# A change to a kernel

A Trainium2 kernel in Tile. Each change is traced through the code before it is run; then its result is given, and at the end why.

## The inputs

From the reference program:

~~~python
D_MODEL = 1024
BATCH = 1
SEQ = 1024
DEPTH = 1
N_MEM = 256
D_MIX = D_MODEL
DN_HEADS = 4
DN_HEAD_DIM = 128
DN_WIDTH = DN_HEADS * DN_HEAD_DIM
CONV_WIDTH = 4
CHUNK = 64
S5_WIDTH = D_MIX - DN_WIDTH
S5_CH_PER_GROUP = 16
S5_GROUPS = S5_WIDTH // S5_CH_PER_GROUP
S5_STATE = 64
X_HEADS = 4
X_HEAD_DIM = D_MODEL // X_HEADS
D_FF = -(-8 * D_MODEL // (3 * 256)) * 256
EPS = 1e-6
OFF_Q = 0
OFF_K = OFF_Q + DN_WIDTH
OFF_V = OFF_K + DN_WIDTH
OFF_Z = OFF_V + DN_WIDTH
OFF_A = OFF_Z + DN_WIDTH
OFF_B = OFF_A + DN_HEADS
OFF_U = OFF_B + DN_HEADS
D_IN = OFF_U + S5_WIDTH
kernel_name = "hymba_deltanet_s5_memxattn_block"
~~~

## The kernel

This version passes the check below. Parts that the changes do not touch are left out, as marked.

~~~python
import math
from contextlib import ExitStack
import numpy as np
import concourse.bass as bass
import concourse.tile as tile
from concourse import mybir
F32 = mybir.dt.float32
F32R = mybir.dt.float32r
I32 = mybir.dt.int32
AF = mybir.ActivationFunctionType
ALU = mybir.AluOpType
AX = mybir.AxisListType
PSUM = bass.MemoryType.PSUM
DRAM = bass.MemoryType.DRAM
P = 128
NT = 1024
HT = 512
KD = 8
NMEM = 256
NFF = 22
EPS = 1e-6
MAGIC = 12582912.0
FF_CHUNKS = [(0, 4), (4, 4), (8, 4), (12, 4), (16, 4), (20, 2)]
C_ID, C_UT, C_DELTA, C_BD, C_LV = 0, 128, 256, 272, 400
C_END = 528
def _consts():
    c = np.zeros((P, C_END), np.float32)
    i = np.arange(P)
    r, k = i[:, None] // 16, i[None, :] // 16
    c[:, C_ID:C_ID + P] = np.eye(P)
    c[:, C_UT:C_UT + P] = (i[None, :] >= i[:, None])
    c[:, C_DELTA:C_DELTA + 16] = (i[:, None] % 16 == np.arange(16)[None, :])
    c[:, C_BD:C_BD + P] = r == k
    c[:, C_LV:C_LV + P] = (k % 2 == 1) & (r == k - 1)
    return c
class Kernel:
    def __init__(self, tc, I, out):
        self.tc, self.nc, self.I, self.out = tc, tc.nc, I, out
        nc = self.nc
        self.v, self.a, self.g, self.te = nc.vector, nc.scalar, nc.gpsimd, nc.tensor
    def load(self, out, in_):
        self.nc.sync.dma_start(out=out, in_=in_)
    def store(self, out, in_):
        self.nc.gpsimd.dma_start(out=out, in_=in_)
    def split(self, src, hi, lo, scale=None, eng=None):
        if scale is None:
            self.a.activation(out=hi, in_=src, func=AF.Copy)
            (eng or self.v).tensor_tensor(out=lo, in0=src, in1=hi.bitcast(F32), op=ALU.subtract)
        else:
            self.a.activation(out=hi, in_=src, func=AF.Copy, scale=scale)
            self.v.scalar_tensor_tensor(out=lo, in0=src, scalar=scale, in1=hi.bitcast(F32), op0=ALU.mult, op1=ALU.subtract)
    def weight(self, src, n, m, eng=None):
        raw = self.wp.tile([P, n, m], F32, name="wraw", bufs=2)
        self.load(raw, src)
        hi = self.wp.tile([P, n, m], F32R, name="whi")
        lo = self.wp.tile([P, n, m], F32R, name="wlo")
        self.split(raw, hi, lo, None, eng)
        return hi, lo
    def mm3(self, ps, wh, wl, xh, xl, first, last):
        mm = self.te.matmul
        mm(ps, wh, xh, start=first, stop=False)
        mm(ps, wh, xl, start=False, stop=False)
        mm(ps, wl, xh, start=False, stop=last)
    def rsqrt(self, y, x, w):
        v = self.v
        v.tensor_scalar(out=y.bitcast(I32), in0=x.bitcast(I32), scalar1=-0.5, scalar2=float(0x5f3759df), op0=ALU.mult, op1=ALU.add)
        for _ in range(3):
            v.tensor_tensor(out=w, in0=y, in1=y, op=ALU.mult)
            v.scalar_tensor_tensor(out=w, in0=w, scalar=-0.5, in1=x, op0=ALU.mult, op1=ALU.mult)
            v.scalar_tensor_tensor(out=y, in0=w, scalar=1.5, in1=y, op0=ALU.add, op1=ALU.mult)
    def cmul(self, eng, orr, oi, ar, ai, br, bi, t1, t2):
        tt = eng.tensor_tensor
        tt(out=t1, in0=ar, in1=br, op=ALU.mult)
        tt(out=t2, in0=ai, in1=bi, op=ALU.mult)
        tt(out=orr, in0=t1, in1=t2, op=ALU.subtract)
        tt(out=t1, in0=ar, in1=bi, op=ALU.mult)
        tt(out=t2, in0=ai, in1=br, op=ALU.mult)
        tt(out=oi, in0=t1, in1=t2, op=ALU.add)
# ... lines 79 to 92 left out
    def colsum(self, ps, srcs):
        for i, x in enumerate(srcs):
            self.te.matmul(ps[:, 64 * i:64 * i + 64], x, self.ones, start=True, stop=True)
        return ps[:, 0:64 * len(srcs)].rearrange("p (t n) -> p t n", n=64)[:, :, 0]
    def rstd(self, acc, nt, name, psum=None):
        ps = psum or self.pa.tile([P, HT], F32, name="aux")
        o = self.colsum(ps, [acc[:, t * P:(t + 1) * P] for t in range(nt)])
        ms = self.sm.tile([P, nt], F32, name="rs_ms")
        self.v.tensor_scalar(out=ms, in0=o, scalar1=1.0 / 1024, scalar2=EPS, op0=ALU.mult, op1=ALU.add)
        rs = self.sm.tile([P, nt], F32, name=name)
        w = self.sm.tile([P, nt], F32, name="rs_w")
        self.rsqrt(rs, ms, w)
        return rs
    def rowbc(self, rs, nt, out, psum=None):
        ps = psum or self.pa.tile([P, HT], F32, name="aux")
        for t in range(nt):
            self.te.matmul(ps[:, t * P:(t + 1) * P], rs[:, t:t + 1].to_broadcast([P, P]), self.ident, start=True, stop=True)
        self.a.activation(out=out, in_=ps[:, 0:nt * P], func=AF.Copy)
    def sumsq(self, acc, src, k, tmp, eng):
        if k == 0:
            self.a.activation(out=acc, in_=src, func=AF.Square)
        else:
            self.a.activation(out=tmp, in_=src, func=AF.Square)
            eng.tensor_tensor(out=acc, in0=acc, in1=tmp, op=ALU.add)
    def s5_setup(self, tp):
        nc, I, v, A, g = self.nc, self.I, self.v, self.a, self.g
        ts, st, tt = v.tensor_scalar, v.scalar_tensor_tensor, v.tensor_tensor
        def small(name, shape=(P, 16)):
            return tp.tile(list(shape), F32, name=name)
        temp = small
        are, aim, ldt = temp("s_are"), temp("s_aim"), temp("s_ldt")
# ... lines 124 to 137 left out
        def rnd(o, x, m, c):
            ts(out=o, in0=x, scalar1=m, scalar2=c, op0=ALU.mult, op1=ALU.add)
            ts(out=o, in0=o, scalar1=MAGIC, scalar2=1.0, op0=ALU.add, op1=ALU.mult)
            ts(out=o, in0=o, scalar1=-MAGIC, scalar2=1.0, op0=ALU.add, op1=ALU.mult)
# ... lines 142 to 147 left out
        def series(p, k):
            f = lambda j: (-1.0) ** (j // 2) / math.factorial(j)
            ts(out=p, in0=z2, scalar1=f(k), scalar2=0.0, op0=ALU.mult, op1=ALU.add)
            for j in range(k - 2, 1, -2):
                st(out=p, in0=p, scalar=f(j), in1=z2, op0=ALU.add, op1=ALU.mult)
# ... lines 153 to 169 left out
        u1, u2 = temp("s_u1", (P, 16, 8)), temp("s_u2", (P, 16, 8))
# ... lines 171 to 196 left out
        acoD = self.dr.tile([2, 8, 2048], F32, name="acoD")
        for k in range(2):
            ps = self.p5.tile([P, HT], F32, name="aux")
# ... lines 200 to 216 left out
        R = small("s_R", (P, 2, 16, P))
        x1, x2 = temp("s_x1", (P, 16, 16)), temp("s_x2", (P, 16, 16))
        ca, cb2 = temp("s_ca", (P, 2, 16)), temp("s_cb", (P, 2, 16))
# ... lines 220 to 236 left out
        self.m8 = m8 = self.cp.tile([P, 16], F32, name="s_m8")
# ... lines 238 to 240 left out
        TD = self.dr.tile([16, 32, 240], F32, name="TD")
# ... lines 242 to 248 left out
    def s5_pre(self, S, m, sp):
        I, v, A, te = self.I, self.v, self.a, self.te
# ... lines 251 to 253 left out
        def T(name, shape, **k):
            return sp.tile(shape, F32, name=name, **k)
        G = T("s_G", [P, 2] + sh[1:])
# ... lines 257 to 271 left out
        half = lambda x: x.rearrange("p (b q) e c -> p b (q e c)", b=2)
        self.store(self.SD[2 * m:2 * m + 2].rearrange("b p f -> p b f")[:, :, 512:1024], half(Gm))
        ps = self.p5.tile([P, HT], F32, name="aux")
# ... lines 275 to 293 left out
    def s5_toeplitz(self, S):
        for j in range(8):
            self.store(self.TT[16 * j:16 * j + 16], S["TD"][:, :, 16 * j:16 * j + P])
    def s5_in(self, b, sp):
        A, te = self.a, self.te
        m, hb = b // 2, slice(HT * (b % 2), HT * (b % 2) + HT)
        M, U4 = sp.tile([P, 1536], F32, name="s_M"), sp.tile([P, 4, P], F32, name="s_U")
        Tt = sp.tile([P, 4, P], F32, name="s_T")
# ... lines 302 to 304 left out
        ps = self.p5.tile([P, HT], F32, name="aux")
        for q in range(4):
            te.matmul(ps[:, q * P:q * P + P], M[:, q * P:q * P + P], U4[:, q, :], start=True, stop=True)
        Pv = sp.tile([P, 2, 2, P], F32, name="s_P")
# ... lines 309 to 313 left out
    def s5_out(self, b, sp, M, U4, Tt, Pv):
        v, A, g, te = self.v, self.a, self.g, self.te
        m, hb = b // 2, slice(HT * (b % 2), HT * (b % 2) + HT)
        tt = v.tensor_tensor
        def T(name, shape):
            return sp.tile(shape, F32, name=name)
        Gm = M[:, 512:1024].rearrange("p (a b c) -> p a b c", a=2, b=2)
        rc, ri = (M[:, 1024 + 256 * k:1280 + 256 * k].rearrange("p (q n) -> p q n", q=2) for k in range(2))
        Z = T("s_Z", [P, 2, 2, P])
# ... lines 323 to 332 left out
        X = T("s_X", [P, 2, 2, P])
# ... lines 334 to 343 left out
        ps = self.p5.tile([P, HT], F32, name="aux")
# ... lines 345 to 348 left out
        Y = T("s_X", [P, 2, 2, P]).rearrange("p a b n -> p (a b) n")
        A.activation(out=Y, in_=ps.rearrange("p (g n) -> p g n", g=4), func=AF.Copy)
        self.load(self.yD[m].rearrange("j (c g) n -> (j c) (g n)", c=16)[:, hb], Y.rearrange("p g n -> p (g n)"))
    def x_prep(self, h):
        xh, xl = self.xs[h]
        acc = self.tmp.tile([P, HT], F32, name="acc%d" % h)
        for k in range(KD):
            raw = self.tmp.tile([P, HT], F32, name=("res", "fsg")[k % 2], bufs=2)
# ... lines 357 to 360 left out
            else:
                sq = self.tmp.tile([P, HT], F32, name="sq", bufs=2)
                self.a.activation(out=sq, in_=raw, func=AF.Square)
                self.g.tensor_tensor(out=acc, in0=acc, in1=sq, op=ALU.add)
        self.xs[h] = (xh, xl, acc)
    def x_stats(self, h, cv):
        xh, xl, acc = self.xs[h]
        mmps = lambda: self.pm.tile([P, HT], F32, name="mm")
        rs = self.rstd(acc, 4, "rsx%d" % h, mmps())
        rb = cv.tile([P, HT], F32, name="rbx%d" % h, bufs=1)
        self.rowbc(rs, 4, rb, mmps())
        self.xs[h] = (xh, xl, rs, rb)
    def gain(self, n, k):
        return self.gains[:, n * KD + k:n * KD + k + 1]
    def proj_tile(self, src, xh, xl, w=None, ps=None):
        wh, wl = w or self.weight(src, KD, P)
        ps = ps or self.pm.tile([P, HT], F32, name="mm")
        for k in range(KD):
            self.mm3(ps, wh[:, k], wl[:, k], xh[:, k], xl[:, k], k == 0, k == KD - 1)
        return ps
    def in_tile(self, n, cv, w=None, px=None, stats=False):
        v = self.v
        w = w or self.weight(self.I["w_in"][n], KD, P)
        out = cv.tile([P, NT], F32, name="it", bufs=5)
        last = None
        for h in range(2):
            ps = self.proj_tile(None, *self.xs[h][0:2], w, px and px.tile([P, HT], F32, name="px"))
            if stats:
                self.x_stats(h, cv)
            rb = self.xs[h][3]
            if n >= 12:
                us = out.rearrange("p (j n) -> p j n", j=8)
                for j in range(8):
                    f = lambda x: x.rearrange("p (n j) -> p j n", j=8)[:, j, :]
                    v.tensor_tensor(out=us[:, 7 - j, 64 * h:64 * h + 64], in0=f(ps), in1=f(rb), op=ALU.mult)
                continue
            pre = cv.tile([P, 4 + HT], F32, name="pre", bufs=3)
            v.tensor_tensor(out=pre[:, 4:], in0=ps, in1=rb, op=ALU.mult)
            if h == 0:
                v.memset(pre[:, 1:4], 0.0)
            else:
                v.tensor_copy(out=pre[:, 1:4], in_=last[:, HT + 1:HT + 4])
            last = pre
            cw = lambda i: self.convw[:, n, i:i + 1]
            acc = out[:, h * HT:(h + 1) * HT]
            self.a.activation(out=acc, in_=pre[:, 1:1 + HT], func=AF.Copy, scale=cw(0))
            for i in (1, 2, 3):
                v.scalar_tensor_tensor(out=acc, in0=pre[:, 1 + i:1 + i + HT], scalar=cw(i), in1=acc, op0=ALU.mult, op1=ALU.add)
            self.a.activation(out=acc, in_=acc, func=AF.Silu)
        if n >= 12:
            self.load(self.uD[n - 12].rearrange("j p n -> p j n"), out.rearrange("p (j n) -> p j n", j=8))
        elif 4 <= n < 8:
            self.load(self.kD[n - 4], out)
        return out.rearrange("p (c t) -> p c t", c=8)
    def zab(self, cv):
        ab = cv.tile([P, 8, 8], F32, name="ab", bufs=1)
        for blk in range(2):
            ws = [self.weight(self.I["w_z"][blk, q], 4, 260) for q in range(2)]
            for c in range(8):
# ... lines 420 to 422 left out
                ps = self.pm.tile([P, HT], F32, name="mm")
# ... lines 424 to 431 left out
                zt = cv.tile([P, 260], F32, name="zt", bufs=2)
# ... lines 433 to 438 left out
    def gates(self, ab, cv):
        v, A = self.v, self.a
        ts, st, tt = v.tensor_scalar, v.scalar_tensor_tensor, v.tensor_tensor
        T = lambda n: cv.tile([P, 8, 4], F32, name=n, bufs=1)
# ... lines 443 to 457 left out
        beta = self.cp.tile([P, 8, 4], F32, name="beta")
# ... lines 459 to 462 left out
        ps = self.p5.tile([P, HT], F32, name="aux")
        self.te.matmul(ps[:, 0:32], self.UT, g_.rearrange("p a b -> p (a b)"), start=True, stop=True)
        gc = self.cp.tile([P, 8, 4], F32, name="gc")
        v.tensor_copy(out=gc, in_=ps[:, 0:32].rearrange("p (a b) -> p a b", a=8))
        eg = self.cp.tile([P, 8, 4], F32, name="eg")
        A.activation(out=eg, in_=gc, func=AF.Exp)
        ps = self.p5.tile([P, HT], F32, name="aux")
        self.te.matmul(ps[0:32, 0:P], g_.rearrange("p a b -> p (a b)"), self.UT, start=True, stop=True)
        gr = cv.tile([32, P], F32, name="gr", bufs=1)
# ... lines 472 to 474 left out
        self.dnv = [self.cp.tile([P, 8, 4], F32, name="dn_" + n) for n in ("al", "b3n", "eq")]
    def dn_a(self, hd, q, k, dp):
        v, A, g, te = self.v, self.a, self.g, self.te
# ... lines 478 to 482 left out
        ps8 = lambda: self.pda.tile(sh, F32, name="da")
        T = lambda name, **k: dp.tile(sh, F32, name=name, **k)
        S = lambda name: dp.tile([P, 8], F32, name=name, bufs=2)
        pmul = lambda o, x, y: g.tensor_tensor(out=o, in0=x, in1=y, op=ALU.mult)
        C = range(8)
# ... lines 488 to 490 left out
        A.activation(out=E, in_=E, func=AF.Abs)
        A.activation(out=E, in_=E, func=AF.Exp, scale=-1.0)
        A.activation(out=Qg, in_=Qg, func=AF.Exp)
# ... lines 494 to 498 left out
        ps = ps8()
# ... lines 500 to 514 left out
        ps = ps8()
        for i in C:
            te.matmul(ps[:, i], k[:, i], k[:, i], start=True, stop=True)
        L = T("d_L", bufs=2)
# ... lines 519 to 522 left out
        tmp = T("d_tmp")
        pmul(tmp, L, bd.unsqueeze(1).to_broadcast(sh))
        Lc = dp.tile([P, 8, 16], F32, name="d_Lc")
        v.tensor_reduce(out=Lc, in_=tmp.rearrange("p c (b j) -> p c j b", b=8), axis=AX.X, op=ALU.add)
        self.load(self.LD[hd], Lc.rearrange("p c j -> p (c j)"))
        R = dp.tile([P, 16, 8, 16], F32, name="d_R")
        self.load(R.rearrange("p i c j -> p (i c j)"),
                  self.LD[hd].rearrange("(b i) f -> b (i f)", b=8).unsqueeze(1).to_broadcast([8, 16, 2048]))
        ps = ps8()
        for i in C:
            te.matmul(ps[:, i], k[:, i], q[:, i], start=True, stop=True)
        at = T("d_at")
# ... lines 535 to 538 left out
        A.activation(out=junk, in_=q, func=AF.Square)
# ... lines 540 to 542 left out
    def keep(self, slot, hd, x):
        self.load(self.XD[:, :, slot, hd, :].rearrange("c p n -> p c n"), x)
    def dn_v(self, hd, vT, b1, dp):
        sh = [P, 8, P]
        ps = self.pda.tile(sh, F32, name="da")
        for i in range(8):
            self.te.transpose(ps[:, i], vT[:, i], self.ident)
        vp = dp.tile(sh, F32, name="d_vp")
        self.v.tensor_tensor(out=vp, in0=ps, in1=b1.unsqueeze(2).to_broadcast(sh), op=ALU.mult)
        self.keep(3, hd, vp)
    def dn_b(self, hd, L, R, dp):
        v, A, g, te = self.v, self.a, self.g, self.te
        tt = v.tensor_tensor
        sh = [P, 8, P]
        bc = lambda x: x.unsqueeze(2).to_broadcast(sh)
        ps8 = lambda: self.pb.tile(sh, F32, name="db")
        T = lambda name, **k: dp.tile(sh, F32, name=name, **k)
        C = range(8)
        bd = self.cst[:, C_BD:C_BD + P]
        d0 = R[:, 0, 0, 0:1]
        v.tensor_copy(out=bass.AP(d0.tensor, d0.offset, [list(d0.ap[0]), [129, 16], [16, 8]]),
                      in_=self.cst[:, C_DELTA:C_DELTA + 16].unsqueeze(2).to_broadcast([P, 16, 8]))
        X = dp.tile([P, 8, 16], F32, name="d_X")
        v.tensor_copy(out=X[:, :, 0], in_=R[:, 0, :, 0])
        for i in range(1, 16):
            tt(out=R[:, i, :, 0:i], in0=R[:, i, :, 0:i], in1=X[:, :, 0:i], op=ALU.mult)
            v.tensor_reduce(out=X[:, :, i], in_=R[:, i, :, 0:i + 1], axis=AX.X, op=ALU.add)
        N, M, Bm = T("d_N"), T("d_M"), T("d_B")
        sb = [P, 8, 8, 16]
        tt(out=N.rearrange("p h (b i) -> p h b i", b=8), in0=X.unsqueeze(2).to_broadcast(sb),
           in1=bd.rearrange("p (b i) -> p b i", b=8).unsqueeze(1).to_broadcast(sb), op=ALU.mult)
        f = lambda x: x.rearrange("p h c -> p (h c)")
        v.transpose(out=f(M), in_=f(N))
        ps = ps8()
        for i in C:
            te.matmul(ps[:, i], L[:, i], N[:, i], start=True, stop=True)
        tt(out=Bm, in0=ps, in1=self.cst[:, C_LV:C_LV + P].unsqueeze(1).to_broadcast(sh), op=ALU.mult)
        ps = ps8()
        for i in C:
            te.matmul(ps[:, i], M[:, i], Bm[:, i], start=True, stop=True)
        tt(out=N, in0=N, in1=ps, op=ALU.add)
        M = T("d_M")
        v.transpose(out=f(M), in_=f(N))
        ps = ps8()
        for i in C:
            te.matmul(ps[:, i], L[:, i], N[:, i], start=True, stop=True)
        Bm = T("d_B")
        g.memset(Bm, 0.0)
        for p in (0, 64):
            A.activation(out=Bm[p:p + 32, :, p + 32:p + 64], in_=ps[p:p + 32, :, p + 32:p + 64], func=AF.Copy)
        ps = ps8()
        for i in C:
            te.matmul(ps[:, i], M[:, i], Bm[:, i], start=True, stop=True)
        for p in (0, 64):
            A.activation(out=N[p:p + 32, :, p + 32:p + 64], in_=ps[p:p + 32, :, p + 32:p + 64], func=AF.Copy)
        mt, mo = (dp.tile([32, 8, 32], F32, name=n) for n in ("d_mt", "d_mo"))
        v.tensor_copy(out=mt, in_=N[0:32, :, 32:64])
        v.transpose(out=f(mo), in_=f(mt))
        A.activation(out=M[32:64, :, 0:32], in_=mo, func=AF.Copy)
        p64 = lambda: self.pb.tile(sh, F32, name="db").rearrange("p a b -> p (a b)")[0:64, 0:HT].rearrange("p (c t) -> p c t", c=8)
        ps = p64()
        for i in C:
            te.matmul(ps[:, i], L[64:P, i, 0:64], N[64:P, i, 64:P], start=True, stop=True)
        B6 = T("d_B")
        A.activation(out=B6[0:64, :, 0:64], in_=ps, func=AF.Copy)
        ps = p64()
        for i in C:
            te.matmul(ps[:, i], M[0:64, i, 0:64], B6[0:64, i, 0:64], start=True, stop=True)
        A.activation(out=N[0:64, :, 64:P], in_=ps, func=AF.Copy)
        self.keep(4, hd, N)
    def dn_seq(self, c, dq):
        v, A, g, te = self.v, self.a, self.g, self.te
        sh = [P, 4, P]
        sl = lambda i: slice(i * P, (i + 1) * P)
        T = lambda name, **k: dq.tile(sh, F32, name=name, **k)
        al, b3n = (x[:, c, :] for x in self.dnv[0:2])
        X, kT = dq.tile([P, 5, 4, P], F32, name="d_X5", bufs=3), T("d_kT", bufs=3)
        self.load(X, self.XD[c])
        self.load(kT, self.kD.rearrange("m p t -> p m t")[:, :, c * P:(c + 1) * P])
        Qg, kd, at, vp, N = (X[:, i] for i in range(5))
        St = self.state
        if c > 0:
            ps = self.ps.tile([P, HT], F32, name="ds")
# ... lines 626 to 632 left out
        ps = self.ps.tile([P, HT], F32, name="ds")
# ... lines 634 to 637 left out
        if c < 7:
            ps = self.ps.tile([P, HT], F32, name="ds")
# ... lines 640 to 648 left out
        po = self.po.tile([P, HT], F32, name="po")
# ... lines 650 to 654 left out
    def dn_tail(self, c, po, dq):
        v, A, g, te = self.v, self.a, self.g, self.te
        sh = [P, 4, P]
        sl = lambda i: slice(i * P, (i + 1) * P)
        T = lambda name, **k: dq.tile(sh, F32, name=name, **k)
# ... lines 660 to 662 left out
        on = T("d_on")
        sso, ro, w4 = (dq.tile([P, 4], F32, name="d_" + n) for n in ("sso", "ro", "w4b"))
# ... lines 665 to 668 left out
        on = T("d_on")
        v.tensor_tensor(out=on, in0=po.rearrange("p (h c) -> p h c", h=4), in1=ro.unsqueeze(2).to_broadcast(sh), op=ALU.mult)
        g.tensor_tensor(out=on, in0=on, in1=sz, op=ALU.mult)
        ps = self.po.tile([P, HT], F32, name="po")
# ... lines 673 to 675 left out
        A.activation(out=mx, in_=ps.rearrange("p (h c) -> p h c", h=4), func=AF.Copy, scale=self.dng)
        self.load(self.mixD[0:4].rearrange("m p t -> p m t")[:, :, c * P:(c + 1) * P], mx)
    def mem_prep(self):
        T = lambda n, i: self.tmp.tile([P, HT], F32, name=n, bufs=i)
        raws, accp = [], []
        for i in range(2):
            raw = self.wp.tile([P, 4, NMEM], F32, name="wraw", bufs=2)
# ... lines 683 to 688 left out
            a = self.tmp.tile([P, HT], F32, name="acc%d" % i)
# ... lines 690 to 692 left out
        acc = accp[0]
        self.g.tensor_tensor(out=acc, in0=acc, in1=accp[1], op=ALU.add)
        self.g.tensor_tensor(out=acc[:, 0:NMEM], in0=acc[:, 0:NMEM], in1=acc[:, NMEM:], op=ALU.add)
        mmps = lambda: self.pm.tile([P, HT], F32, name="mm")
        rs = self.rstd(acc, 2, "rsm", mmps())
        rb = mmps()
        for t in range(2):
            self.te.matmul(rb[:, t * P:(t + 1) * P], rs[:, t:t + 1].to_broadcast([P, P]), self.ident, start=True, stop=True)
        mh, ml = [], []
        for i in range(4):
            names = (("acc0", 1), ("acc1", 1), ("res", 2), ("res", 2)), (("sq", 2), ("sq", 2), ("fsg", 2), ("fsg", 2))
            h, l = (self.tmp.tile([P, HT], F32, name=n[i][0], bufs=n[i][1]).rearrange("p (k t) -> p k t", k=2) for n in names)
            r = raws[i // 2][:, 2 * (i % 2):2 * (i % 2) + 2]
            for j in range(2):
                self.v.scalar_tensor_tensor(out=r[:, j], in0=r[:, j], scalar=self.gain(2, 2 * i + j), in1=rb[:, 0:NMEM],
                                            op0=ALU.mult, op1=ALU.mult)
            h, l = h.bitcast(F32R), l.bitcast(F32R)
            self.split(r, h, l)
            mh += [h[:, j] for j in range(2)]
            ml += [l[:, j] for j in range(2)]
        return mh, ml
    def mem_k(self, kv, mem):
        mh, ml = mem
        self.kh, self.kl = [], []
        for m in range(KD):
            wh, wl = self.weight(self.I["w_xk"][m], KD, P, self.g)
            ps = self.pm.tile([P, HT], F32, name="mm")
            for k in range(KD):
                self.mm3(ps[:, 0:NMEM], wh[:, k], wl[:, k], mh[k], ml[k], k == 0, k == KD - 1)
            i = m % 4
            if i == 0:
                kh, kl = (kv.tile([P, NT], F32R, name=n, bufs=4) for n in ("acth", "actl"))
            o = slice(i * NMEM, (i + 1) * NMEM)
            self.kh.append(kh[:, o])
            self.kl.append(kl[:, o])
            self.split(ps[:, 0:NMEM], kh[:, o], kl[:, o])
    def mem_v(self, kv, mem):
        mh, ml = mem
        self.vh, self.vl = ([kv.tile([P, NT], F32R, name=n, bufs=4) for _ in range(2)] for n in ("acth", "actl"))
        mm = self.te.matmul
        for c in range(2):
            pss = [self.pm.tile([P, HT], F32, name="mm") for _ in range(2)]
            for kp in range(4):
                wh, wl = self.weight(self.I["w_xv"][c, kp], 2, HT, self.g)
                for i in range(2):
                    k = 2 * kp + i
                    for t in range(2):
                        s = slice(t * P, (t + 1) * P)
                        mm(pss[t], mh[k][:, s], wh[:, i], start=(k == 0), stop=False)
                        mm(pss[t], mh[k][:, s], wl[:, i], start=False, stop=False)
                        mm(pss[t], ml[k][:, s], wh[:, i], start=False, stop=(k == KD - 1))
            o = slice(c * HT, (c + 1) * HT)
            for t in range(2):
                self.split(pss[t], self.vh[t][:, o], self.vl[t][:, o])
    def glu(self, q8):
        T = lambda n, sh=(P, HT): self.tmp.tile(list(sh), F32, name=n, bufs=2)
        y8 = [[q8.tile([P, 4, HT], F32R, name="q8") for _ in range(2)] for h in range(2)]
        for m in range(4):
            for h in range(2):
                yh, yl = y8[h]
                yr = T("res").rearrange("p (j n) -> p j n", j=8)
                self.load(yr, self.yD[m].rearrange("j p n -> p j n")[:, :, 64 * h:64 * h + 64])
                ys = T("sq")
                self.a.activation(out=ys.rearrange("p (n j) -> p j n", j=8), in_=yr, func=AF.Gelu_apprx_tanh)
                self.split(ys, yh[:, m], yl[:, m])
        for m in range(4):
            wh, wl = self.weight(self.I["w_glu"][m], 4, P, self.g)
            for h in range(2):
                yh, yl = y8[h]
                ps = self.pm.tile([P, HT], F32, name="mm")
                for k in range(4):
                    self.mm3(ps, wh[:, k], wl[:, k], yh[:, k], yl[:, k], k == 0, k == 3)
                sg = T("fsg")
                self.a.activation(out=sg, in_=ps, func=AF.Sigmoid, bias=self.bglu[:, m:m + 1])
                yy = T("sq")
                self.v.tensor_tensor(out=yy, in0=yh[:, m].bitcast(F32), in1=yl[:, m].bitcast(F32), op=ALU.add)
                self.g.tensor_tensor(out=yy, in0=yy, in1=sg, op=ALU.mult)
                self.load(self.mixD[4 + m][:, h * HT:(h + 1) * HT], yy)
    def resid(self, w, order, xs, res, accs):
        ws = {}
        for m, h in order:
            if m not in ws:
                ws[m] = self.weight(w[m], KD, P)
            ps = self.proj_tile(None, *xs[h], ws[m])
            dst = self.hT[:, m, h * HT:(h + 1) * HT]
            if res is None:
                self.v.tensor_tensor(out=dst, in0=dst, in1=ps, op=ALU.add)
            else:
                r = self.tmp.tile([P, HT], F32, name="res", bufs=2)
                self.load(r, res[:, m, h * HT:(h + 1) * HT])
                self.v.tensor_tensor(out=dst, in0=r, in1=ps, op=ALU.add)
            sq = self.tmp.tile([P, HT], F32, name="sq", bufs=2)
            self.sumsq(accs[h], dst, m, sq, self.g)
    def mix_prep(self, h):
        xh, xl = self.ab_tiles()
        for k in (4, 5, 6, 7, 0, 1, 2, 3):
            raw = self.tmp.tile([P, HT], F32, name="res", bufs=2)
            self.load(raw, self.mixD[k][:, h * HT:(h + 1) * HT])
            self.split(raw, xh[:, k], xl[:, k])
        return xh, xl
    def ab_tiles(self):
        return [self.ab.tile([P, KD, HT], F32R, name=n) for n in ("AH", "AL")]
    def xattn(self, h, rs, qp):
        v, A, te = self.v, self.a, self.te
        mm = te.matmul
        xh = self.ab.tile([P, KD, HT], F32R, name="AH")
        xl = self.ab.tile([P, KD, HT], F32R, name="AL")
        for k in range(KD):
            self.split(self.hT[:, k, h * HT:(h + 1) * HT], xh[:, k], xl[:, k], self.gain(1, k))
        oh = self.ab.tile([P, KD, HT], F32R, name="AH")
        ol = self.ab.tile([P, KD, HT], F32R, name="AL")
        s16, n16 = self.sm.tile([P, 4], F32, name="at_s"), self.sm.tile([P, 4], F32, name="at_n")
        v.tensor_scalar(out=s16, in0=rs, scalar1=1.0 / 16, scalar2=1.0, op0=ALU.mult, op1=ALU.mult)
        v.tensor_scalar(out=n16, in0=rs, scalar1=-1.0 / 16, scalar2=1.0, op0=ALU.mult, op1=ALU.mult)
        def queries(hd):
            qh, ql = qp.tile([P, 2, HT], F32R, name="qh", bufs=2), qp.tile([P, 2, HT], F32R, name="ql", bufs=2)
            for d in range(2):
                ps = self.proj_tile(self.I["w_xq"][2 * hd + d], xh, xl)
                self.split(ps, qh[:, d], ql[:, d])
            return qh, ql
        def scores(hd, qh, ql):
            p = qp.tile([P, 4, NMEM], F32, name="p")
            mx, nb, sm, rr = (self.sm.tile([P, 4], F32, name="at_" + n) for n in ("mx", "nb", "sm", "rr"))
            for t2 in range(2):
                ps = self.pa.tile([P, 2, NMEM], F32, name="aux")
# ... lines 818 to 836 left out
        def values(hd, p):
            pT = []
            for mt in range(2):
                ps = self.pa.tile([P, HT], F32, name="aux")
                for t in range(4):
                    te.transpose(ps[:, t * P:(t + 1) * P], p[:, t, mt * P:(mt + 1) * P], self.ident)
                ph, pl = self.tmp.tile([P, HT], F32, name="fsg", bufs=2).bitcast(F32R), qp.tile([P, HT], F32R, name="pl%d" % mt)
                self.split(ps, ph, pl)
                pT.append((ph, pl))
            for d in range(2):
                kk = 2 * hd + d
                cs = slice(kk * P, (kk + 1) * P)
                ps = self.pm.tile([P, HT], F32, name="mm")
                for mt in range(2):
                    self.mm3(ps, self.vh[mt][:, cs], self.vl[mt][:, cs], pT[mt][0], pT[mt][1], mt == 0, mt == 1)
                self.split(ps, oh[:, kk], ol[:, kk])
        q = queries(0)
        for hd in range(4):
# ... lines 855 to 857 left out
            values(hd, p)
        return oh, ol
    def ffn_prep(self, h, acc):
        rs = self.rstd(acc, 4, "rsf")
        rb = self.tmp.tile([P, HT], F32, name="res", bufs=2)
        self.rowbc(rs, 4, rb)
        xh = self.ab.tile([P, KD, HT], F32R, name="AH")
        xl = self.ab.tile([P, KD, HT], F32R, name="AL")
        for k in range(KD):
            t = self.tmp.tile([P, HT], F32, name="sq", bufs=2)
            self.v.scalar_tensor_tensor(out=t, in0=self.hT[:, k, h * HT:(h + 1) * HT], scalar=self.gain(3, k), in1=rb,
                                        op0=ALU.mult, op1=ALU.mult)
            self.split(t, xh[:, k], xl[:, k])
        return xh, xl
    def ff_act(self, f, halves, xs, dst, fp):
        gh, gl = self.weight(self.I["w_gate"][f], KD, P)
        uh, ul = self.weight(self.I["w_up"][f], KD, P)
        for h in halves:
            xh, xl = xs[h]
            pg = self.pm.tile([P, HT], F32, name="mm")
            for k in range(KD):
                self.mm3(pg, gh[:, k], gl[:, k], xh[:, k], xl[:, k], k == 0, k == KD - 1)
            pu = self.pm.tile([P, HT], F32, name="mm")
            for k in range(KD):
                self.mm3(pu, uh[:, k], ul[:, k], xh[:, k], xl[:, k], k == 0, k == KD - 1)
            sg = self.tmp.tile([P, HT], F32, name="fsg", bufs=2)
            self.a.activation(out=sg, in_=pg, func=AF.Silu)
            self.v.tensor_tensor(out=sg, in0=sg, in1=pu, op=ALU.mult)
            o = slice(h * HT, (h + 1) * HT)
            self.split(sg, dst[0][:, o], dst[1][:, o])
    def ff_down(self, f0, n, m, halves, act):
        wh, wl = self.weight(self.I["w_down"][m][:, f0:f0 + n], n, P)
        for h in halves:
            o = slice(h * HT, (h + 1) * HT)
            ps = self.pa.tile([P, HT], F32, name="aux")
            for i in range(n):
                ah, al = act[f0 + i]
                self.mm3(ps, wh[:, i], wl[:, i], ah[:, o], al[:, o], i == 0, i == n - 1)
            dst = self.hT[:, m, o]
            self.v.tensor_tensor(out=dst, in0=dst, in1=ps, op=ALU.add)
    def final(self, h, acc):
        rs = self.rstd(acc, 4, "rsf")
        rb = self.tmp.tile([P, HT], F32, name="res", bufs=2)
        self.rowbc(rs, 4, rb)
        o = slice(h * HT, (h + 1) * HT)
        for m in range(KD):
            t = self.tmp.tile([P, HT], F32, name="sq", bufs=2)
            self.v.scalar_tensor_tensor(out=t, in0=self.hT[:, m, o], scalar=self.gain(4, m), in1=rb, op0=ALU.mult, op1=ALU.mult)
            self.load(self.out[m][:, o], t)
    def consts(self):
        cp, I = self.cp, self.I
        self.cst = cp.tile([P, C_END], F32, name="cst")
        self.load(self.cst, I["consts"])
        self.ident, self.UT = self.cst[:, C_ID:C_ID + P], self.cst[:, C_UT:C_UT + P]
        self.ones = cp.tile([P, 64], F32, name="ones")
        self.v.memset(self.ones, 1.0)
        self.convw = cp.tile([P, 12, 4], F32, name="convw")
        self.load(self.convw, I["convw"])
        self.dtb = cp.tile([P, 4], F32, name="dtb")
        self.load(self.dtb, I["dn_dt_bias"].to_broadcast([P, 4]))
        self.nega = cp.tile([P, 4], F32, name="nega")
        self.load(self.nega, I["dn_a_log"].to_broadcast([P, 4]))
        ne = [cp.tile([P, 4], F32, name="ne%d" % i) for i in range(3)]
        self.exact_exp(self.nega, self.nega, *ne)
        self.v.tensor_scalar(out=self.nega, in0=self.nega, scalar1=-1.0, scalar2=1.0, op0=ALU.mult, op1=ALU.mult)
        self.dng = cp.tile([P, 1], F32, name="dng")
        self.load(self.dng, I["dn_norm_g"])
        self.bglu = cp.tile([P, 4], F32, name="bglu")
        self.load(self.bglu, I["b_glu"])
    def emit(self, ctx):
        tc, nc, I = self.tc, self.nc, self.I
        pool = lambda name, side="left", **k: tc.tile_pool(name=name, side=side, **k)
        self.dr = ctx.enter_context(tc.tile_pool(name="dr", bufs=1, space=DRAM))
        self.uD = self.dr.tile([4, 8, P, P], F32, name="uD")
        self.yD = self.dr.tile([4, 8, P, P], F32, name="yD")
        self.zD = self.dr.tile([8, P, HT], F32, name="zD")
        self.gD = self.dr.tile([32, P], F32, name="gD")
        self.LD = self.dr.tile([4, P, P], F32, name="LD")
        self.SD = self.dr.tile([8, P, 1536], F32, name="SD")
        self.TT = self.dr.tile([P, 32, P], F32, name="TT")
        self.kD = self.dr.tile([4, P, NT], F32, name="kD")
        self.XD = self.dr.tile([8, P, 5, 4, P], F32, name="XD")
        self.mixD = self.dr.tile([8, P, NT], F32, name="mixD")
        psum = lambda name, bufs: tc.tile_pool(name=name, bufs=bufs, space=PSUM)
        self.pm = ctx.enter_context(psum("pm", 3))
        self.cp = cp = ctx.enter_context(pool("cp", bufs=1))
        self.sm = ctx.enter_context(pool("sm", bufs=2))
        self.wp = ctx.enter_context(pool("wp", bufs=3))
        self.tmp = ctx.enter_context(pool("tmp", bufs=1))
        self.xs, self.state = {}, None
        self.gains = cp.tile([P, 5 * KD], F32, name="gains")
        self.load(self.gains, I["gains"])
        s5p = ExitStack()
        self.p5 = s5p.enter_context(psum("ps5", 1))
        with pool("cv", bufs=1) as cv, pool("ab0", bufs=1) as self.ab:
            w0 = self.weight(I["w_in"][12], KD, P)
            for h in range(2):
                self.xs[h] = [self.ab.tile([P, KD, HT], F32R, name="A%s%d" % (n, h)) for n in "HL"]
# ... lines 956 to 958 left out
            with psum("px", 4) as px:
                self.in_tile(12, cv, w0, px, True)
                for n in (13, 14, 15):
                    self.in_tile(n, cv, None, px)
            with pool("s5t", "right", bufs=1) as tp:
                S = self.s5_setup(tp)
# ... lines 965 to 968 left out
            with pool("dp", "right", bufs=1) as dp, psum("pda", 1) as self.pda, psum("pdb", 1) as self.pb:
                for hd in range(4):
                    k, q = self.in_tile(4 + hd, cv), self.in_tile(hd, cv)
                    B = self.dn_a(hd, q, k, dp)
# ... lines 973 to 975 left out
        kv = ctx.enter_context(pool("kv", bufs=1))
        kv.tile([P, 544], F32, name="pad")
        with pool("sq", "right", bufs=2) as dq, psum("pds", 2) as self.ps, psum("pdo", 2) as self.po:
            po = {}
            for c in range(9):
                if c < 8:
                    po[c] = self.dn_seq(c, dq)
                if c > 0:
                    self.dn_tail(c - 1, po[c - 1], dq)
            with pool("s5b", bufs=2) as sb:
                s = self.s5_in(0, sb)
                for b in range(8):
                    s2 = self.s5_in(b + 1, sb) if b < 7 else None
                    self.s5_out(b, sb, *s)
                    s = s2
            mem = self.mem_prep()
            self.mem_k(kv, mem)
            self.mem_v(kv, mem)
            with pool("q8", bufs=4) as q8:
                self.glu(q8)
        s5p.close()
        self.pa = ctx.enter_context(psum("pa", 5))
        self.ab = ctx.enter_context(pool("ab", bufs=2))
        hp = ctx.enter_context(pool("hp", bufs=1))
        self.hT = hp.tile([P, KD, NT], F32, name="hT")
        xs = {h: self.mix_prep(h) for h in range(2)}
        accs = [self.tmp.tile([P, HT], F32, name="acc%d" % h) for h in range(2)]
        order = [(m, h) for m in range(6) for h in range(2)] + [(6, 0), (7, 0), (6, 1), (7, 1)]
        half = lambda h: [(m, h) for m in range(KD)]
        rss = {}
        with pool("qp", "right", bufs=1) as qp:
            self.resid(I["w_out"], order, xs, I["xT"], accs)
            for h in range(2):
                rss[h] = self.rstd(accs[h], 4, "rsa%d" % h)
            o = {0: self.xattn(0, rss[0], qp)}
            self.resid(I["w_xo"], half(0), o, None, accs)
            o = {1: self.xattn(1, rss[1], qp)}
            xs = {0: self.ffn_prep(0, accs[0])}
            self.resid(I["w_xo"], half(1), o, None, accs)
        fp = ctx.enter_context(pool("fp", "right", bufs=1))
        act = {}
        def act_tile(f):
            p, n = (kv, 4) if f % 7 < 4 else (fp, 3)
            act[f] = (p.tile([P, NT], F32R, name="acth", bufs=n), p.tile([P, NT], F32R, name="actl", bufs=n))
        f0, n = FF_CHUNKS[0]
        for f in range(f0, f0 + n):
            act_tile(f)
            self.ff_act(f, [0], xs, act[f], fp)
        xs[1] = self.ffn_prep(1, accs[1])
        for f in range(f0, f0 + n):
            self.ff_act(f, [1], xs, act[f], fp)
        for ci, (f0, n) in enumerate(FF_CHUNKS):
            if ci:
                for f in range(f0, f0 + n):
                    act_tile(f)
                    self.ff_act(f, [0, 1], xs, act[f], fp)
            if ci < len(FF_CHUNKS) - 1:
                for m in range(KD):
                    self.ff_down(f0, n, m, [0, 1], act)
            else:
                for h in range(2):
                    for m in range(KD):
                        self.ff_down(f0, n, m, [h], act)
                        sq = self.tmp.tile([P, HT], F32, name="sq", bufs=2)
                        self.sumsq(accs[h], self.hT[:, m, h * HT:(h + 1) * HT], m, sq, self.g)
                    self.final(h, accs[h])
def _layout(x, mem, norm_mix_g, w_in, conv_w, dn_a_log, dn_dt_bias, dn_norm_g,
            s5_a_re, s5_a_im, s5_b_re, s5_b_im, s5_c_re, s5_c_im, s5_d, s5_log_dt,
            s5_w_glu, s5_b_glu, w_out, norm_x_g, norm_mem_g, w_xq, w_xk, w_xv, w_xo,
            norm_ffn_g, w_gate, w_up, w_down, norm_final_g):
    c = np.ascontiguousarray
    chan = lambda v: v.reshape(-1, P).T
# ... lines 1048 to 1052 left out
    wi = w_in[0]
    pu = np.arange(512).reshape(4, 8, 16).transpose(0, 2, 1).reshape(-1)
    wo = np.concatenate([w_out[0][:512], w_out[0][512:][pu]])
    I = {
        "xT": tok(x[0]),
# ... lines 1058 to 1083 left out
def kernel(**inputs):
    import concourse.bacc as bacc
    from concourse.bass_utils import run_bass_kernel_spmd
    arrays = _layout(**{k: np.asarray(v) for k, v in inputs.items()})
    nc = bacc.Bacc("TRN2", target_bir_lowering=False, num_devices=1)
    I = {n: nc.dram_tensor("in_" + n, a.shape, mybir.dt.from_np(a.dtype), kind="ExternalInput").ap() for n, a in arrays.items()}
    out = nc.dram_tensor("out_hT", (KD, P, NT), F32, kind="ExternalOutput").ap()
    with tile.TileContext(nc, schedule_with_timeline_sim=True) as tc, ExitStack() as ctx:
        Kernel(tc, I, out).emit(ctx)
    r = run_bass_kernel_spmd(nc, [{"in_" + n: a for n, a in arrays.items()}], core_ids=[0])
    got = r.results[0]["out_hT"]
    return np.ascontiguousarray(got.reshape(KD * P, NT).T).reshape(1, NT, KD * P)
~~~

## The check

Each version is built for the chip and then run in the instruction-level simulator with its race detector on. The run must end, and the outputs must be finite and agree with the reference within bounds. A version can fail by a data race, a semaphore race, a deadlock, NaN or inf, wrong values, a read of memory that it has not written, or a refusal by the build. The simulator fills memory that was never written with NaN and refuses most reads of bytes that still belong to an earlier tile. Tile gives a tile its slot at its first write; tiles of one tag take their slots in the order in which the code first writes them, while other ready work may be reordered; a deadlock over slots is found when the kernel is built. The race detector takes semaphore waits and drains, with what follows from them, as order. Queue order serves between TensorE's matmuls and transposes, except in the row-tile case below; on another engine it does not order a compute instruction's write after an earlier compute instruction's read, whatever the distance. It also counts as data races, when nothing orders them, two engines on one PSUM bank and 32-partition quadrant, reads included; two matmuls from different row tiles of one tiling mode into one bank and quadrant; and two Pool instructions in which different Q7 cores both read or both write the same 16 partitions, the cores being counted from each operand's start partition. A wait on an engine's compute instruction covers its earlier compute instructions. Most reads of SBUF or PSUM bytes last written under another tensor's name are refused, padding included.

## Change 1, to the kernel above

~~~diff
--- before.py
+++ after.py
@@ -20,7 +20,7 @@
 NFF = 22
 EPS = 1e-6
 MAGIC = 12582912.0
-FF_CHUNKS = [(0, 4), (4, 4), (8, 4), (12, 4), (16, 4), (20, 2)]
+FF_CHUNKS = [(0, 6), (6, 6), (12, 6), (18, 4)]
 C_ID, C_UT, C_DELTA, C_BD, C_LV = 0, 128, 256, 272, 400
 C_END = 528
 def _consts():
@@ -714,6 +714,7 @@
     def mem_k(self, kv, mem):
         mh, ml = mem
         self.kh, self.kl = [], []
+        kv4 = [kv.tile([P, 4, HT], F32R, name="x%d" % n).rearrange("p (a b) t -> p a (b t)", a=2) for n in range(2)]
         for m in range(KD):
             wh, wl = self.weight(self.I["w_xk"][m], KD, P, self.g)
             ps = self.pm.tile([P, HT], F32, name="mm")
@@ -721,14 +722,15 @@
                 self.mm3(ps[:, 0:NMEM], wh[:, k], wl[:, k], mh[k], ml[k], k == 0, k == KD - 1)
             i = m % 4
             if i == 0:
-                kh, kl = (kv.tile([P, NT], F32R, name=n, bufs=4) for n in ("acth", "actl"))
+                kh, kl = (kv4[n][:, m // 4] for n in range(2))
             o = slice(i * NMEM, (i + 1) * NMEM)
             self.kh.append(kh[:, o])
             self.kl.append(kl[:, o])
             self.split(ps[:, 0:NMEM], kh[:, o], kl[:, o])
     def mem_v(self, kv, mem):
         mh, ml = mem
-        self.vh, self.vl = ([kv.tile([P, NT], F32R, name=n, bufs=4) for _ in range(2)] for n in ("acth", "actl"))
+        kv4 = [kv.tile([P, 4, HT], F32R, name="x%d" % n).rearrange("p (a b) t -> p a (b t)", a=2) for n in (2, 3)]
+        self.vh, self.vl = ([x[:, i] for i in range(2)] for x in kv4)
         mm = self.te.matmul
         for c in range(2):
             pss = [self.pm.tile([P, HT], F32, name="mm") for _ in range(2)]
@@ -869,22 +871,116 @@
                                         op0=ALU.mult, op1=ALU.mult)
             self.split(t, xh[:, k], xl[:, k])
         return xh, xl
-    def ff_act(self, f, halves, xs, dst, fp):
-        gh, gl = self.weight(self.I["w_gate"][f], KD, P)
-        uh, ul = self.weight(self.I["w_up"][f], KD, P)
-        for h in halves:
-            xh, xl = xs[h]
-            pg = self.pm.tile([P, HT], F32, name="mm")
-            for k in range(KD):
-                self.mm3(pg, gh[:, k], gl[:, k], xh[:, k], xl[:, k], k == 0, k == KD - 1)
-            pu = self.pm.tile([P, HT], F32, name="mm")
-            for k in range(KD):
-                self.mm3(pu, uh[:, k], ul[:, k], xh[:, k], xl[:, k], k == 0, k == KD - 1)
-            sg = self.tmp.tile([P, HT], F32, name="fsg", bufs=2)
-            self.a.activation(out=sg, in_=pg, func=AF.Silu)
-            self.v.tensor_tensor(out=sg, in0=sg, in1=pu, op=ALU.mult)
-            o = slice(h * HT, (h + 1) * HT)
-            self.split(sg, dst[0][:, o], dst[1][:, o])
+    def ffn_prep2(self, acc, x0, xp, kx, T4):
+        v, g = self.v, self.g
+        h0, l0 = x0
+        rs = self.rstd(acc, 4, "rsf")
+        rb = self.tmp.tile([P, HT], F32, name="acc0")
+        self.rowbc(rs, 4, rb)
+        K4 = range(4)
+        b22 = [xp.tile([P, HT], F32, name="sg", bufs=4) for k in K4]
+        b12 = [self.tmp.tile([P, HT], F32, name=("res", "sq")[k // 2], bufs=2) for k in K4]
+        B22, T3 = kx
+        T12 = [self.ab.tile([P, KD, HT], F32R, name=n) for n in ("AH", "AL")]
+        T1, T2 = ([t[:, 4 * i:4 * i + 4] for t in T12] for i in range(2))
+        def norm(o, k):
+            v.scalar_tensor_tensor(out=o, in0=self.hT[:, k, HT:NT], scalar=self.gain(3, k), in1=rb, op0=ALU.mult, op1=ALU.mult)
+        for k in K4:
+            norm(b22[k], 4 + k)
+            self.split(b22[k], B22[0][:, k], B22[1][:, k])
+        for k in K4:
+            norm(b12[k], k)
+            t = self.tmp.tile([P, HT], F32, name="fsg", bufs=2)
+            v.tensor_tensor(out=t, in0=b22[k], in1=b12[k], op=ALU.subtract)
+            self.split(t, T3[0][:, k], T3[1][:, k], None, g)
+        for k in K4:
+            t = b12[k]
+            v.tensor_tensor(out=t, in0=t, in1=h0[:, k].bitcast(F32), op=ALU.subtract)
+            v.tensor_tensor(out=t, in0=t, in1=l0[:, k].bitcast(F32), op=ALU.subtract)
+            u = b22[k]
+            v.tensor_tensor(out=u, in0=u, in1=t, op=ALU.subtract)
+            self.split(u, T2[0][:, k], T2[1][:, k])
+            self.split(t, T1[0][:, k], T1[1][:, k], None, g)
+        for k in K4:
+            u = b22[k]
+            v.tensor_tensor(out=u, in0=h0[:, 4 + k].bitcast(F32), in1=u, op=ALU.subtract)
+            v.tensor_tensor(out=u, in0=u, in1=l0[:, 4 + k].bitcast(F32), op=ALU.add)
+            self.split(u, T4[0][:, k], T4[1][:, k])
+        b = [[t[:, 4 * i:4 * i + 4] for t in x0] for i in range(2)]
+        return {1: b[0], 2: b[1], 3: B22, 4: T4, 5: T1, 6: T2, 7: T3}
+    def raw_pair(self, f, xp):
+        raws = []
+        for n, pool, name in (("w_gate", self.wp, "wraw"), ("w_up", xp, "graw")):
+            r = [pool.tile([P, KD, P], F32, name=name, bufs=2) for i in range(2)]
+            for i in range(2):
+                self.load(r[i], self.I[n][f + i])
+            raws.append([[r[i][:, 4 * j:4 * j + 4] for j in range(2)] for i in range(2)])
+        return raws
+    def ff_pair(self, f, raws, X, xp, gp):
+        v, A, g = self.v, self.a, self.g
+        U = range(2)
+        bank = lambda p, n: [p.tile([P, HT], F32, name=n) for _ in U]
+        pA, pB, pE, pD = [None] * 2, [None] * 2, [None] * 2, [None] * 2
+        p1, u2, u4, s3, sg = {}, {}, {}, {}, {}
+        T = lambda p, n, k=2: p.tile([P, HT], F32, name=n, bufs=k)
+        def product(n, u, src, ps, first, eng=None):
+            w = self.wp.tile([P, KD, P], F32R, name=("whi", "wlo")[u])
+            self.split(src, w[:, 0:4], w[:, 4:8], None, eng)
+            xh, xl = X[n]
+            for k in range(4):
+                self.mm3(ps, w[:, k], w[:, 4 + k], xh[:, k], xl[:, k], first and k == 0, k == 3)
+        def result(u, i, k, a, ps):
+            if u == 0:
+                c = sg[i, k] = T(xp, "sg", 4)
+                v.tensor_tensor(out=c, in0=a, in1=ps, op=ALU.add)
+                A.activation(out=c, in_=c, func=AF.Silu)
+            else:
+                c = T(gp, "ca", 4)
+                v.tensor_tensor(out=c, in0=a, in1=ps, op=ALU.add)
+                g.tensor_tensor(out=c, in0=c, in1=sg[i, k], op=ALU.mult)
+                self.load(self.actD[f + i][:, k * HT:(k + 1) * HT], c)
+        def copy(o, ps):
+            A.activation(out=o, in_=ps, func=AF.Copy)
+            return o
+        for u in U:
+            pA[u] = self.pa.tile([P, HT], F32, name="aux")
+            product(1, u, raws[u][0][0], pA[u], True)
+            p1[u] = copy(T(gp, "p1"), pA[u])
+        for u in U:
+            pB[u] = self.pm.tile([P, HT], F32, name="mm")
+            product(2, u, raws[u][0][1], pB[u], True)
+            result(u, 0, 0, p1[u], pB[u])
+        for u in U:
+            (a11, a12), (a21, a22) = raws[u]
+            s3[u] = gp.tile([P, 4, P], F32, name="s3", bufs=2)
+            v.tensor_tensor(out=s3[u], in0=a11, in1=a21, op=ALU.subtract)
+            v.tensor_tensor(out=a21, in0=a21, in1=a22, op=ALU.add)
+            v.tensor_tensor(out=a11, in0=a21, in1=a11, op=ALU.subtract)
+            v.tensor_tensor(out=a12, in0=a12, in1=a11, op=ALU.subtract)
+            pD[u] = self.pm.tile([P, HT], F32, name="mm")
+            product(3, u, a12, pD[u], True)
+        for u in U:
+            pE[u] = self.pa.tile([P, HT], F32, name="aux")
+            product(7, u, s3[u], pE[u], True, g)
+        for u in U:
+            product(6, u, raws[u][0][0], pA[u], False)
+            u2[u] = copy(T(self.tmp, "sq"), pA[u])
+        for u in U:
+            product(5, u, raws[u][1][0], pA[u], False, g)
+            u4[u] = copy(T(self.tmp, "fsg"), pA[u])
+            result(u, 1, 1, u4[u], pE[u])
+            result(u, 0, 1, u4[u], pD[u])
+        for u in U:
+            product(4, u, raws[u][1][1], pE[u], False, g)
+            result(u, 1, 0, u2[u], pE[u])
+    def ff_load(self, f, n, ap):
+        act = {}
+        for i in range(f, f + n):
+            raw = ap.tile([P, NT], F32, name="actr", bufs=2)
+            self.load(raw, self.actD[i])
+            act[i] = [ap.tile([P, NT], F32R, name=t, bufs=12) for t in ("acth", "actl")]
+            self.split(raw, *act[i])
+        return act
     def ff_down(self, f0, n, m, halves, act):
         wh, wl = self.weight(self.I["w_down"][m][:, f0:f0 + n], n, P)
         for h in halves:
@@ -937,6 +1033,8 @@
         self.TT = self.dr.tile([P, 32, P], F32, name="TT")
         self.kD = self.dr.tile([4, P, NT], F32, name="kD")
         self.XD = self.dr.tile([8, P, 5, 4, P], F32, name="XD")
+        self.hD = self.dr.tile([P, KD, NT], F32, name="hD")
+        self.actD = self.dr.tile([NFF, P, NT], F32, name="actD")
         self.mixD = self.dr.tile([8, P, NT], F32, name="mixD")
         psum = lambda name, bufs: tc.tile_pool(name=name, bufs=bufs, space=PSUM)
         self.pm = ctx.enter_context(psum("pm", 3))
@@ -973,7 +1071,8 @@
                     v_ = self.in_tile(8 + hd, cv)
                     self.dn_v(hd, v_, B[2], dp)
                     self.dn_b(hd, B[0], B[1], dp)
-        kv = ctx.enter_context(pool("kv", bufs=1))
+        mid = ExitStack()
+        kv = mid.enter_context(pool("kv", bufs=1))
         kv.tile([P, 544], F32, name="pad")
         with pool("sq", "right", bufs=2) as dq, psum("pds", 2) as self.ps, psum("pdo", 2) as self.po:
             po = {}
@@ -995,8 +1094,9 @@
                 self.glu(q8)
         s5p.close()
         self.pa = ctx.enter_context(psum("pa", 5))
-        self.ab = ctx.enter_context(pool("ab", bufs=2))
-        hp = ctx.enter_context(pool("hp", bufs=1))
+        self.ab = mid.enter_context(pool("ab", bufs=2))
+        hs = ExitStack()
+        hp = hs.enter_context(pool("hp", bufs=1))
         self.hT = hp.tile([P, KD, NT], F32, name="hT")
         xs = {h: self.mix_prep(h) for h in range(2)}
         accs = [self.tmp.tile([P, HT], F32, name="acc%d" % h) for h in range(2)]
@@ -1010,28 +1110,36 @@
             o = {0: self.xattn(0, rss[0], qp)}
             self.resid(I["w_xo"], half(0), o, None, accs)
             o = {1: self.xattn(1, rss[1], qp)}
-            xs = {0: self.ffn_prep(0, accs[0])}
-            self.resid(I["w_xo"], half(1), o, None, accs)
-        fp = ctx.enter_context(pool("fp", "right", bufs=1))
-        act = {}
-        def act_tile(f):
-            p, n = (kv, 4) if f % 7 < 4 else (fp, 3)
-            act[f] = (p.tile([P, NT], F32R, name="acth", bufs=n), p.tile([P, NT], F32R, name="actl", bufs=n))
-        f0, n = FF_CHUNKS[0]
-        for f in range(f0, f0 + n):
-            act_tile(f)
-            self.ff_act(f, [0], xs, act[f], fp)
-        xs[1] = self.ffn_prep(1, accs[1])
-        for f in range(f0, f0 + n):
-            self.ff_act(f, [1], xs, act[f], fp)
+            x0 = self.ffn_prep(0, accs[0])
+            hs_ = [slice(h * HT, (h + 1) * HT) for h in range(2)]
+            self.load(self.hD[:, :, hs_[0]], self.hT[:, :, hs_[0]])
+        xp = mid.enter_context(pool("xp", "right", bufs=1))
+        raws = self.raw_pair(0, xp)
+        self.resid(I["w_xo"], half(1), o, None, accs)
+        kx = [[kv.tile([P, 4, HT], F32R, name=n, bufs=1) for n in ns] for ns in (("x0", "x1"), ("x2", "x3"))]
+        self.load(self.hD[:, :, hs_[1]], self.hT[:, :, hs_[1]])
+        hT = self.hT
+        hs.close()
+        gp = mid.enter_context(pool("gp", bufs=1))
+        T4 = [gp.tile([P, 4, HT], F32R, name=n) for n in ("T4h", "T4l")]
+        X = self.ffn_prep2(accs[1], x0, xp, kx, T4)
+        for f in range(0, NFF, 2):
+            self.ff_pair(f, raws, X, xp, gp)
+            raws = self.raw_pair(f + 2, xp) if f + 2 < NFF else None
+        mid.close()
+        hp = ctx.enter_context(pool("hp2", bufs=1))
+        self.hT = hp.tile([P, KD, NT], F32, name="hT")
+        ap = ctx.enter_context(pool("ap", "right", bufs=1))
+        act = self.ff_load(*FF_CHUNKS[0], ap)
+        for m in range(KD):
+            self.load(self.hT[:, m], self.hD[:, m])
+        accs = [self.tmp.tile([P, HT], F32, name="acc%d" % h) for h in range(2)]
         for ci, (f0, n) in enumerate(FF_CHUNKS):
-            if ci:
-                for f in range(f0, f0 + n):
-                    act_tile(f)
-                    self.ff_act(f, [0, 1], xs, act[f], fp)
             if ci < len(FF_CHUNKS) - 1:
+                nxt = self.ff_load(*FF_CHUNKS[ci + 1], ap)
                 for m in range(KD):
                     self.ff_down(f0, n, m, [0, 1], act)
+                act = nxt
             else:
                 for h in range(2):
                     for m in range(KD):
~~~

### Trace

1. The hunks in order.
 - `FF_CHUNKS` becomes four chunks (6, 6, 6, 4), which sum to 22.
 - `mem_k`/`mem_v`: keys and values move to `kv` tags `x0`..`x3`, each [P,4,HT], viewed as two [P,1024] rows.
 - `ff_act` goes. `ffn_prep2`, `raw_pair`, `ff_pair` and `ff_load` come. They touch, among others, tags `wraw`, `whi`, `wlo` (wp); `graw`, `sg` (xp); `p1`, `ca`, `s3`, `T4h`, `T4l` (gp); `res`, `sq`, `fsg`, `acc0` (tmp); `AH`/`AL`; PSUM tags `aux` (5) and `mm` (3).
 - DRAM tiles `hD` and `actD` are added.
 - `kv` and `ab` move to the stack `mid`, and `hp` to `hs`.
 - The tail of `emit` is reordered: `raw_pair(0)` before `resid(half(1))`, then `hs.close()`, `ffn_prep2`, eleven pairs, `mid.close()`, reload of `hT`, down projection.

2. `mem_k`/`mem_v`. The rearrange `"p (a b) t -> p a (b t)"` with a=2 turns [P,4,512] into [P,2,1024]. m=0..3 use row 0 and m=4..7 use row 1; i=0 covers columns 0:256 and i=3 covers 768:1024. `self.split` writes each slice that `scores` and `values` later use. Size is 4 × 8 KiB = 32 KiB, the same as the former 8 × 4 KiB. The indices close.

3. Is the product scheme right? `raws[u][i][j]` is output tile f+i and contraction half j, so A11, A12, A21, A22. The in-place lines give s3 = A11−A21, a21 = S1 = A21+A22, a11 = S2 = S1−A11, a12 = S4 = A12−S2. In `ffn_prep2`, t = B12−B11 = T1, u = B22−T1 = T2, T3 = B22−B12, and the fourth operand is B21−T2.
 - C11: `p1` + `pB` = P1+P2.
 - `pA` after product 6 is P1+P6 = U2; after product 5 it is U2+P5 = U4.
 - C22 = U4+P7 (`pE`); C12 = U4+P3 (`pD`).
 - `pE` after product 4 is P7 + A22(B21−T2), so C21 = U2 + `pE`.
 All four agree with the Winograd form, the sign of the fourth operand included.

4. Do the written bits allow `product(6, u, ..., pA[u], False)`? Product 1 started the bank with `start=True` at k=0, and each `aux` tile owns a bank. The Trainium skill's PSUM page says a matmul without `first_mm` adds where the bit is set, and that `last_mm` has no observable effect. So resuming after `stop=True` adds. Closed.

5. PSUM slots. One pair takes `aux` for pA0, pA1, pE0, pE1 (4 of 5) and `mm` for pB0, pB1, pD0, pD1 (4 tiles over 3 slots). pD1 needs the slot of pB0 or pB1, freed by `result(u, 0, 0, ...)`, which comes earlier and needs no pD. No cycle there.

6. `AH`/`AL`, two slots each. The order is mix0, mix1, xattn0 xh, oh, xattn1 xh, oh, x0, T12. x0 takes xattn1's xh slot after its queries. T12 takes oh's slot after `resid(half(1))`. x0 and T12 then coexist in two slots. Closed by the order of first writes.

7. `hT` after `hs.close()`. `norm` reads `self.hT[:, k, HT:NT]` while `gp` is open in the space of `hp`. The first `gp` write is in the last loop of `ffn_prep2` (`T4`), after all eight norms, and a release depends on all accessors. Whether the builder accepts a read traced after the close is not decided by the printed lines. This stays open but does not count as a finding.

8. Space. `xp` is 4×2 + 2×4 = 16 KiB, against 24 KiB for the former `fp`. `gp` is 16+4+8+4 = 32 KiB, equal to the `hT` it replaces. `ap` is 8 + 24×4 = 104 KiB, with `kv` and `ab` gone. No growth above the former peak.

9. The prefetch. `raw_pair(0, xp)` runs this for `w_gate`: `r = [pool.tile([P, KD, P], F32, name=name, bufs=2) for i in range(2)]`, with pool `self.wp` and name `"wraw"`. Both tiles are written by `self.load(r[i], ...)`. `weight` uses the same pool and tag: `raw = self.wp.tile([P, n, m], F32, name="wraw", bufs=2)`. So after `raw_pair(0)` both `wraw` slots hold gate tiles 0 and 1.

10. What follows in code order? `self.resid(I["w_xo"], half(1), o, None, accs)`. Its first trip (m=0, h=1) calls `self.weight(w[0], KD, P)`, the third `wraw` tile of this run. It needs a slot freed by gate tile 0 or 1. Can resid's tile be written ahead of the gate tiles? No: tiles of one tag get their first writes in code order, and the gate loads come first.

11. When is gate tile 0 released? Its last readers are in `ff_pair(0)`: `product(1, 0, raws[0][0][0], ...)`, product 2, the in-place subtractions, product 3 and product 6. Tile 1 lasts until product 5 and `product(4, u, raws[u][1][1], ...)`. Could those reads run early, since the splits need no X? Each goes through `w = self.wp.tile([P, KD, P], F32R, name=("whi", "wlo")[u])`. For u=0 the tag is `whi`, the tag `weight` fills for resid. Resid's eight `whi` tiles precede in code order, so product 1's `whi` must be first written after all eight, and each of those needs a resid `wraw` load.

12. The cycle closes: the resid m=0 `wraw` load waits for a gate tile's release; that release waits for the product splits into `whi`; those wait for the first writes of resid's `whi` for m=0..7; these wait for that load. A second path joins it: product 6 also accumulates into `pA` with T2, which needs `accs[1]` complete after resid. The middle trips (m=3) never begin, nor does the last (m=7). The third buffer of `whi` does not help, because the order of first writes, not the slot count, blocks it.

13. Is a later prefetch alike? `raw_pair(f + 2, xp)` comes after `ff_pair(f)` and no `weight` call stands between it and the next `ff_pair`, so those trips (f=2, 10, 20) are free of it. `ff_down` runs after the last pair has released its tiles. `graw` belongs only to `raw_pair`. Only the first call is affected.

14. Remaining places. `rb` under `acc0` follows `accs[0]`, last read by `ffn_prep(0)`. `actD` is written in full per f (both i, both halves) before `ff_load`. `hD` halves are both stored before the reload into `hT`. None precedes the cycle of step 12.

15. Weighing. The open point of step 7 is only possible. The slot cycle of steps 9 to 12 holds on every schedule allowed by first writes in code order, and it shows while the kernel is built. The forecast is a deadlock over the `wraw` slots, between the early gate prefetch and the second-half output projection.

Verdict before the run: it deadlocks (chance of passing: 4 in 100).

### Result

The version deadlocked.

~~~text
DeadlockException: Deadlock detected!
Tile wraw_7437 (needed by I-7438, InstDMACopy from kernel.py::42) is waiting for a slot of tag 'wraw' (without tag= or offset=, a tile's tag is its name) of pool 'wp' (bufs=2); all of that tag's slots are held by wraw_7429, wraw_7430.
Tile graw_8111 (needed by I-8113, InstDMACopy from kernel.py::42) is waiting for a slot of tag 'graw' (without tag= or offset=, a tile's tag is its name) of pool 'xp' (bufs=2); all of that tag's slots are held by graw_7433, graw_7434.
If the tiles on a line above must be live at the same time, raise bufs= for their tag or give some of them another tag.
  line 1199, in kernel: with tile.TileContext(nc, schedule_with_timeline_sim=True) as tc, ExitStack() as ctx:
~~~

## Trying a fix

Steps 9 to 12 found this. `wraw_7429` and `wraw_7430` are the two gate tiles of `raw_pair(0, xp)`; `wraw_7437` is the first `w_xo` tile of `resid`. `graw_8111` waits behind. Issuing the prefetch after `resid` suffices.

~~~diff
--- before.py
+++ after.py
@@ -1115,6 +1115,6 @@
             self.load(self.hD[:, :, hs_[0]], self.hT[:, :, hs_[0]])
         xp = mid.enter_context(pool("xp", "right", bufs=1))
+        self.resid(I["w_xo"], half(1), o, None, accs)
         raws = self.raw_pair(0, xp)
-        self.resid(I["w_xo"], half(1), o, None, accs)
         kx = [[kv.tile([P, 4, HT], F32R, name=n, bufs=1) for n in ns] for ns in (("x0", "x1"), ("x2", "x3"))]
         self.load(self.hD[:, :, hs_[1]], self.hT[:, :, hs_[1]])
~~~

All eight `wraw` and `whi` tiles of `resid` now precede the gate tiles, so no projection load waits for a pair. Later prefetches already follow their pair, and no slot count or space changes. What the deadlock may have hidden is step 7: `norm` reads `hT` after `hs.close()`. Tracing got past that, and `T4` is written after all norms, so a second fault is possible but not likely. Chance of passing: 85 in 100.

The patched version stopped with an error in the simulator.

~~~text
RuntimeError: I-7991: start=False matmul into aux_7839 outside an open accumulation group in that PSUM bank (none started, already stopped, or the data belongs to another group): missing start=True?
~~~

### A second try, on top of the first

The build now finishes, so the slot deadlock is gone. It had hidden a second fault, which step 4 wrongly closed. The message says that I-7991 accumulates into `aux_7839` with no group open. `product` ends every call with `stop` true at `k == 3`. Product 1 or 7 therefore closes its bank's group, after which products 6 and 5 resume `pA[u]`, and product 4 resumes `pE[u]`, with `first` False. `aux_7839` is most likely a `pA` bank at product 6. A repair can give all three an open group. Leaving groups open would have engines read partial sums before the stop. Starting a new group each time and adding the earlier sums from SBUF reads only closed groups: `p1` into `u2`, `u2` into `u4`, and P7 into `u2`.

~~~diff
--- before.py
+++ after.py
@@ -964,13 +964,16 @@
             product(7, u, s3[u], pE[u], True, g)
         for u in U:
-            product(6, u, raws[u][0][0], pA[u], False)
-            u2[u] = copy(T(self.tmp, "sq"), pA[u])
+            product(6, u, raws[u][0][0], pA[u], True)
+            u2[u] = T(self.tmp, "sq")
+            v.tensor_tensor(out=u2[u], in0=p1[u], in1=pA[u], op=ALU.add)
         for u in U:
-            product(5, u, raws[u][1][0], pA[u], False, g)
-            u4[u] = copy(T(self.tmp, "fsg"), pA[u])
+            product(5, u, raws[u][1][0], pA[u], True, g)
+            u4[u] = T(self.tmp, "fsg")
+            v.tensor_tensor(out=u4[u], in0=u2[u], in1=pA[u], op=ALU.add)
             result(u, 1, 1, u4[u], pE[u])
+            v.tensor_tensor(out=u2[u], in0=u2[u], in1=pE[u], op=ALU.add)
             result(u, 0, 1, u4[u], pD[u])
         for u in U:
-            product(4, u, raws[u][1][1], pE[u], False, g)
+            product(4, u, raws[u][1][1], pE[u], True, g)
             result(u, 1, 0, u2[u], pE[u])
     def ff_load(self, f, n, ap):
~~~

Every group now starts and stops within one `product` call, and each bank is read before its next start. C21 is U2 + P7 + P4 as before, and each new add takes one PSUM input. No tile is added; `p1` only lives until product 6, inside its two slots. What remains is a fault later in the simulated run, such as the `hT` read of step 7 or the error bound of the Winograd sums. Both look less likely than a pass. Chance of passing: 82 in 100.

The patched version passed the check.

The pass confirms both repairs together, though not on a chip; whether products 5 and 4 needed their edits was not tested alone. The patch cures both faults for the check, without added barriers. It gives up the gate prefetch ahead of `resid(half(1))` and the resumed PSUM sums, now Vector adds. The late `hT` read and the Winograd error also pass.

## Why change 1 failed

Two rules decide the case, and they are independent.

The first comes from the check's text: tiles of one tag are first written in code order, and a tile gets its slot at that write. Before the change `weight` loaded and split each raw tile in one call, and `mem_prep`, which also fills `wraw`, splits its two tiles before the next `weight` call. No raw tile was held across another projection.

The second comes from the simulator's message: a matmul with `start=False`, as this kernel issues it, needs a group still open in its bank, and `stop=True` closes it. The old `ff_act` and `ff_down` ran each sum from one start to one stop, and so never resumed a bank. On the chip the Trainium skill's PSUM page gives `last_mm` no observable effect, so there the resumed sum would add; this second fault is the check's alone.

On a chip. The build stops while the instructions are being ordered, so no program exists and nothing reaches a chip.

The trace in hindsight. Steps 9 to 12 decided the deadlock, and the first run after the move bore them out. One passage in step 12 is false: "A second path joins it: product 6 also accumulates into `pA` with T2". The gate tile is read by product 6's split, not by its matmul, so T2 holds no `wraw` slot. A second path, to gate tile 1, does run through three-slot `whi`: product 5's split reuses product 3's slot, and product 3's matmuls need B22, hence `accs[1]`. The main circle does not need it.

Step 4 is false for the check: "So resuming after `stop=True` adds. Closed." It argued from the chip's bits alone, and the simulator refuses the resumption. The deadlock hid this until the first try.

Recounting agrees on 16 KiB for `xp`, 32 for `gp`, 104 for `ap`, and eight `whi` tiles of resid. The point that step 7 left open is now settled: the patched version still reads `hT` after `hs.close()`, and it passed. No deciding step rested on left-out lines.

To carry over. When a load is hoisted above code that draws on the same pool tag, count the slots it holds, and check whether anything its readers wait for, such as the first write of a tile of another tag or a result, can only come after that intervening code. When a PSUM bank is resumed, check the simulator's rule on open groups as well as the chip's written bits.
